# A change to a kernel

A Trainium2 kernel in Tile for eight cores. Each change is traced through the code before it is run; then its result is given, and at the end why.

## The inputs

From the reference program:

~~~python
D_MODEL = 1024
BATCH = 1
SEQ = 1024
DEPTH = 2
CHUNK = 64
Q_BLOCK = 2 * CHUNK
N_MIXERS = 2
CONV_WIDTH = 3
MIX_WIDTH = D_MODEL
SB_HEADS = 16
SB_HEAD_DIM = MIX_WIDTH // SB_HEADS
N_MEM = 256
MEM_HEADS = 4
MEM_HEAD_DIM = 128
MEM_WIDTH = MEM_HEADS * MEM_HEAD_DIM
IN_WIDTH = 3 * MIX_WIDTH + MEM_WIDTH
OUT_WIDTH = MIX_WIDTH + MEM_WIDTH
D_FF = -(-(8 * D_MODEL) // (3 * 256)) * 256
N_CONV_LAYERS = (DEPTH + N_MIXERS - 1) // N_MIXERS
EPS = 1e-6
kernel_name = "hybrid_shortconv_stickbreaking_memxattn"
_drawn_inputs = setup_float32
def setup_float32(seed: int = 0) -> dict:
    key = jax.random.key(0)
    ks = jax.random.split(key, 13)
    f32 = jnp.float32
    x = jax.random.normal(ks[0], (BATCH, SEQ, D_MODEL), f32)
    mem = jax.random.normal(ks[1], (BATCH, N_MEM, D_MODEL), f32)
    w_in = jax.random.normal(ks[2], (DEPTH, D_MODEL, IN_WIDTH), f32) * D_MODEL ** -0.5
    w_out = jax.random.normal(ks[3], (DEPTH, OUT_WIDTH, D_MODEL), f32) * OUT_WIDTH ** -0.5
    w_mem_kv = jax.random.normal(ks[4], (DEPTH, D_MODEL, 2 * MEM_WIDTH), f32) * D_MODEL ** -0.5
    w_conv = jax.random.normal(ks[5], (N_CONV_LAYERS, CONV_WIDTH, MIX_WIDTH), f32) * CONV_WIDTH ** -0.5
    w_ffn_in = jax.random.normal(ks[6], (DEPTH, D_MODEL, 2 * D_FF), f32) * D_MODEL ** -0.5
    w_ffn_out = jax.random.normal(ks[7], (DEPTH, D_FF, D_MODEL), f32) * D_FF ** -0.5
    g_mix = 1.0 + 0.02 * jax.random.normal(ks[8], (DEPTH, D_MODEL), f32)
    g_mem = 1.0 + 0.02 * jax.random.normal(ks[9], (DEPTH, D_MODEL), f32)
    g_ffn = 1.0 + 0.02 * jax.random.normal(ks[10], (DEPTH, D_MODEL), f32)
    g_q = 1.0 + 0.02 * jax.random.normal(ks[11], (DEPTH, MEM_HEAD_DIM), f32)
    g_k = 1.0 + 0.02 * jax.random.normal(ks[12], (DEPTH, MEM_HEAD_DIM), f32)
    return {"x": x, "mem": mem, "w_in": w_in, "w_out": w_out, "w_mem_kv": w_mem_kv,
            "w_conv": w_conv, "w_ffn_in": w_ffn_in, "w_ffn_out": w_ffn_out,
            "g_mix": g_mix, "g_mem": g_mem, "g_ffn": g_ffn, "g_q": g_q, "g_k": g_k}
def setup_float32(seed=0):
    import zlib
    import numpy as np
    out = dict(_drawn_inputs(seed))
    spreads = {}
    factors = {'g_mem': 8.0, 'g_ffn': 3.366, 'g_q': 8.0, 'g_k': 8.0}
    for name, (base, spread) in spreads.items():
        noise = np.random.default_rng([zlib.crc32(name.encode()), seed]).standard_normal(out[name].shape)
        drawn = base * np.exp(spread * noise) if base else spread * noise
        out[name] = __import__('jax').numpy.asarray(drawn.astype(out[name].dtype))
    for name, factor in factors.items():
        out[name] = (out[name] * factor).astype(out[name].dtype)
    return out
def setup_inputs():
    return {k: jnp.asarray(v).astype(jnp.bfloat16) for k, v in setup_float32(0).items()}
~~~

## The kernel

This version passes the check below.

~~~python
from concourse import mybir
import concourse.bass as bass
BF = mybir.dt.bfloat16
F32 = mybir.dt.float32
I32 = mybir.dt.int32
AF = mybir.ActivationFunctionType
ALU = mybir.AluOpType
AX = mybir.AxisListType
ALL = ("core_a", "core_b", "hbm")
EPS = 1e-6
NEG = -1e30
def input_shard_spec():
    return {
        "w_out": (None, None, ALL),
        "w_ffn_out": (None, None, ALL),
        "w_conv": (None, None, ALL),
    }
def kernel(tc, ins, outs):
    nc = tc.nc
    x, mem = ins["x"][0], ins["mem"][0]
    out = outs[0][0]
    pid = nc.partition_id()
    par = pid % 2
    head = pid // 2
    ch2 = nc.s_assert_within(pid + 16 - ((pid + 2) // 8) * 2, 16, 21,
                             skip_runtime_bounds_check_because="pid is in range(8), so the value is in 16..21")
    dv, ac, pe, gp, sp = nc.vector, nc.scalar, nc.tensor, nc.gpsimd, nc.sync
    with tc.sbuf_pool(name="wts", bufs=1) as wp, \
            tc.sbuf_pool(name="acts", bufs=1) as ap, \
            tc.sbuf_pool(name="work", bufs=2) as wk, \
            tc.psum_pool(name="psum", bufs=1) as pp:
        def acc(name="acc"):
            return pp.tile([128, 512], F32, name=name, tag="acc", bufs=5)
        def small(shape, dt, name="sm"):
            return pp.tile(shape, dt, name=name, tag="sm", bufs=3)
        xrt = ap.tile([128, 16, 512], BF, name="xrt")
        xr = [xrt[:, 8 * h:8 * h + 8, :] for h in range(2)]
        xv = xrt[:].rearrange("p a b -> p (a b)").rearrange("p (R k f) -> p R k f", R=8, k=8)
        x1 = [ap.tile([128, 8, 512], BF, name=f"x1{h}") for h in range(2)]
        hb = [[ap.tile([128, 8, 512], BF, name=f"hb{h}{t}") for t in range(3)] for h in range(2)]
        mx = [hb[h][0] for h in range(2)]
        mo = [hb[h][1][:].rearrange("p a b -> p (a b)").rearrange("p (t r f) -> p t r f", t=2, r=8) for h in range(2)]
        ssx = ap.tile([128, 8], F32, name="ssx")
        ssr = [[ap.tile([128, 8, 4], F32, name=f"ssr{h}{i}") for i in range(3)] for h in range(2)]
        def flat(t, lo, n):
            return t[:, lo:lo + n, :].rearrange("p a b -> p (a b)")
        identf = ap.tile([128, 128], F32, name="identf")
        ident = ap.tile([128, 128], BF, name="ident")
        negm = ap.tile([128, 128], BF, name="negm")
        ntri = ap.tile([128, 128], BF, name="ntri")
        nones = ap.tile([128, 128], BF, name="nones")
        onesb = ap.tile([128, 1], BF, name="onesb")
        c128 = ap.tile([128, 1], F32, name="c128")
        for t in (ident, identf):
            dv.memset(t[:], 0.0)
            gp.affine_select(t[:], t[:], pattern=[[-1, 128]], compare_op=ALU.not_equal, fill=1.0, base=0, channel_multiplier=1)
        warmact = wk.tile([128, 1], F32, name="warmact", tag="s4", bufs=2)
        dv.memset(warmact[:], 0.0)
        ac.activation(warmact[:], warmact[:], AF.Square)
        dv.memset(negm[:], 0.0)
        gp.affine_select(negm[:], negm[:], pattern=[[1, 128]], compare_op=ALU.is_gt, fill=NEG, base=0, channel_multiplier=-1)
        dv.memset(nones[:], -1.0)
        gp.affine_select(ntri[:], nones[:], pattern=[[-1, 128]], compare_op=ALU.is_ge, fill=0.0, base=0, channel_multiplier=1)
        dv.memset(onesb[:], 1.0 / 1024)
        nhalf = ap.tile([128, 8], F32, name="nhalf")
        dv.memset(nhalf[:], -0.5)
        dv.memset(c128[:], 1.0 / 128)
        xown = wk.tile([128, 512], F32, name="xown", tag="g1", bufs=2)[:].bitcast(BF)
        sp.dma_start(out=xown, in_=x[bass.ds(pid * 128, 128), :])
        grow = ap.tile([34, 128], BF, name="grow")
        ac.dma_start(out=grow[0:16, :], in_=ins["g_mem"].rearrange("l (k p) -> (l k) p", p=128))
        ac.dma_start(out=grow[16:24, :], in_=ins["g_mix"][0].rearrange("(k p) -> k p", p=128))
        ac.dma_start(out=grow[24:26, :], in_=ins["g_ffn"][:, bass.ds(pid * 128, 128)])
        ac.dma_start(out=grow[26:27, :], in_=ins["g_mix"][1:2, bass.ds(pid * 128, 128)])
        ac.dma_start(out=grow[27:29, :], in_=ins["g_q"][:, :])
        ac.dma_start(out=grow[29:31, :], in_=ins["g_k"][:, :])
        ac.dma_start(out=grow[31:34, :], in_=ins["w_conv"][0])
        shared = [xrt[:]] + [t[:] for t in x1 + hb[0] + hb[1] + ssr[0] + ssr[1] + [ssx]]
        NS = 40
        msched = tc.manual_schedule(engines={mybir.EngineType.PE, mybir.EngineType.Activation, mybir.EngineType.DVE, mybir.EngineType.SP, mybir.EngineType.Pool})
        msched.__enter__()
        cctx = tc.collective(replica_groups=[list(range(8))], shared_outs=shared, sems=NS)
        cc = cctx.__enter__()
        nsem = [0]
        def bcast(dst, src, pattern, mode="repeat"):
            s = cc.sems[nsem[0]]
            nsem[0] += 1
            inc = cc.remote_dma_broadcast_einops(dst, src, remote_sem=s, **{mode: pattern})
            cc.wait_inc(s, inc, acquire=[dst])
        def gate(t, src):
            dv.tensor_copy(t[:, 0, 0:1], src)
        def load_kv(l):
            raw = flat(hb[1][2], 4, 4).rearrange("p (k n) -> p k n", k=8) if l else \
                wk.tile([128, 8, 256], BF, name="kvraw", tag="kvraw", bufs=1)
            for s in range(2):
                sp.dma_start(
                    out=raw[:, :, s * 128:(s + 1) * 128],
                    in_=ins["w_mem_kv"][l][:, bass.ds(head * 128 + s * 512, 128)].rearrange("(k p) n -> p k n", p=128))
            return raw
        def load_q(l, t):
            sp.dma_start(out=t, in_=ins["w_in"][l][:, bass.ds(head * 128 + 3072, 128)].rearrange("(k p) n -> p k n", p=128))
        def load_in_part(l, t, s):
            sp.dma_start(out=t[:, :, s * 128:(s + 1) * 128],
                         in_=ins["w_in"][l][:, bass.ds(pid * 128 + s * 1024, 128)].rearrange("(k p) n -> p k n", p=128))
        def load_in(l, after=None):
            t = wp.tile([128, 8, 384], BF, name=f"win{l}")
            if after is not None:
                gate(t, after)
            for s in range(3):
                load_in_part(l, t, s)
            return t
        def load_out(l, after=None):
            t = wp.tile([128, 12, 128], BF, name=f"wout{l}")
            if after is not None:
                gate(t, after)
            sp.dma_start(out=t[:], in_=ins["w_out"][l].rearrange("(k p) n -> p k n", p=128))
            return t
        def load_f1(l, after=None):
            t = wp.tile([128, 8, 768], BF, name="wf1", tag="wf1")
            if after is not None:
                gate(t, after)
            for s in range(2):
                sp.dma_start(out=t[:, :, s * 256:(s + 1) * 256],
                             in_=ins["w_ffn_in"][l][:, bass.ds(pid * 256 + s * 2816, 256)].rearrange("(k p) n -> p k n", p=128))
            for s in range(2):
                sp.dma_start(out=t[:, :, 512 + s * 128:640 + s * 128],
                             in_=ins["w_ffn_in"][l][:, bass.ds(ch2 * 128 + s * 2816, 128)].rearrange("(k p) n -> p k n", p=128))
            return t
        def load_f2(l, after=None):
            t = wp.tile([128, 22, 128], BF, name="wf2", tag="wf2")
            if after is not None:
                gate(t, after)
            sp.dma_start(out=t[:], in_=ins["w_ffn_out"][l].rearrange("(k p) n -> p k n", p=128))
            return t
        def rsqrt(t, n, name):
            r = ap.tile([128, n], F32, name=name)
            gp.tensor_tensor(r[:], t, nhalf[:, :n], op=ALU.pow)
            return r
        def weave(*lists):
            lists = [list(x) for x in lists]
            while any(lists):
                for x in lists:
                    if x:
                        x.pop(0)()
        wz = wk.tile([128, 512], BF, name="wz", tag="mt", bufs=2)
        dv.memset(wz[:], 0.0)
        def warm(n):
            ps = acc("warm")
            for _ in range(n):
                pe.matmul(ps[:], wz[:, 0:128], wz[:], start=True, stop=True)
        warm(7)
        memT = ap.tile([128, 8, 256], BF, name="memT")
        mmean = ap.tile([128, 2], F32, name="mmean")
        kvs = {}
        def mem_T(t):
            tp = small([128, 8, 128], BF, "tpm")
            for k in range(8):
                pe.transpose(tp[:, k, :], memn[:, t, k * 128:(k + 1) * 128], ident[:])
            dv.tensor_copy(memT[:, :, t * 128:(t + 1) * 128], tp[:])
        def fold_tiles():
            return [wk.tile([128, 8, 256], BF, name=n, tag=n, bufs=1) for n in ("kvhi", "kvlo")]
        def fold_lo(l, raw, hi, lo, k):
            dv.scalar_tensor_tensor(lo[:, k, :], in0=raw[:, k, :], scalar=gmemf[:, l, k:k + 1], in1=hi[:, k, :], op0=ALU.mult, op1=ALU.subtract)
        def mem_kv(l, fold):
            vh = ap.tile([128, 2, 128], BF, name=f"vh{l}")
            vl = ap.tile([128, 2, 128], BF, name=f"vl{l}") if l == 0 else None
            khT = ap.tile([128, 256], F32, name=f"khT{l}")
            ks = ap.tile([128, 2], F32, name=f"ks{l}")
            kvs[l] = (khT, vh, vl)
            pss = []
            mm = [acc("kvps")[:, 0:256] if l else small([128, 256], F32, "kvps")[:] for t in range(2)]
            for i, w in enumerate(fold):
                for k in range(8):
                    for t in range(2):
                        pe.matmul(mm[t], memT[:, k, t * 128:(t + 1) * 128], w[:, k, :], start=i == 0 and k == 0, stop=i == 1 and k == 7)
                if i == 0:
                    yield
            yield
            for t in range(2):
                ps = mm[t]
                kv = wk.tile([128, 256], F32, name="kvf", tag="kvf", bufs=2)
                ac.copy(kv[:], ps)
                junk = wk.tile([128, 128], F32, name="junk2", tag="junk2", bufs=2)
                ac.activation(junk[:], kv[:, 0:128], AF.Square, scale=128 ** -0.5, accum_out=ks[:, t:t + 1])
                dv.tensor_scalar(vh[:, t, :], kv[:, 128:256], mrstd[:, t:t + 1], None, op0=ALU.mult)
                if l == 0:
                    dv.scalar_tensor_tensor(vl[:, t, :], in0=kv[:, 128:256], scalar=mrstd[:, t:t + 1], in1=vh[:, t, :],
                                            op0=ALU.mult, op1=ALU.subtract)
                pss.append(kv)
            yield
            gp.tensor_tensor(ks[:], ks[:], meps[:], op=ALU.add)
            rk = rsqrt(ks[:], 2, f"rk{l}")
            kns = []
            for t in range(2):
                kn = wk.tile([128, 128], F32, name="kn", tag="kn", bufs=2)
                dv.tensor_scalar(kn[:], pss[t][:, 0:128], rk[:, t:t + 1], None, op0=ALU.mult)
                kns.append(kn)
            yield
            for t in range(2):
                tp = small([128, 128], F32, "tpk")
                pe.transpose(tp[:], kns[t][:], identf[:])
                dv.tensor_scalar(khT[:, t * 128:(t + 1) * 128], tp[:], gqk[:, l:l + 1], None, op0=ALU.mult)
            yield
        xo = [ap.tile([128, 512], F32, name=f"xo{h}") for h in range(2)]
        xog = [ap.tile([128, 512], F32, name=f"xog{h}") for h in range(2)]
        def split_cols(cols):
            hl = wk.tile([128, 2, 4], BF, name="hl", tag="hl", bufs=2)
            dv.tensor_copy(hl[:, 0, :], cols[:, 0:4])
            dv.tensor_tensor(hl[:, 1, :], cols[:, 0:4], hl[:, 0, :], op=ALU.subtract)
            return hl
        def spread_hl(hl, name):
            ps = small([128, 512], F32, "spr")
            for t in range(4):
                for i in range(2):
                    pe.matmul(ps[:, t * 128:(t + 1) * 128], hl[:, i, t:t + 1].to_broadcast([128, 128]), ident[:],
                              start=i == 0, stop=i == 1)
            b = wk.tile([128, 512], F32, name=name, tag="rb", bufs=3)
            ac.copy(b[:], ps[:])
            return b
        def spread(cols, name):
            return spread_hl(split_cols(cols), name)
        def recv_stats(h, i):
            ss = wk.tile([128, 4], F32, name="ss4", tag="ss4", bufs=2)
            dv.tensor_reduce(ss[:], ssr[h][i][:].rearrange("p r t -> p t r"), axis=AX.X, op=ALU.add)
            m = ap.tile([128, 4], F32, name=f"m_{i}{h}")
            gp.tensor_scalar(m[:], ss[:], EPS, None, op0=ALU.add)
            return m, rsqrt(m[:], 4, f"r_{i}{h}")
        def xq_copy(l, h):
            if l == 0:
                xq = flat(hb[h][2], 0, 4).rearrange("p (t k f) -> p t k f", t=2, k=8)
                gp.tensor_copy(xq, xv[:, bass.ds(par * 2 + 4 * h, 2), :, :])
                return [xq[:, :, k, :] for k in range(8)]
            xq = wk.tile([128, 8, 256], BF, name="xq", tag="xq", bufs=1)
            dv.tensor_copy(xq[:], xr[h][:, :, bass.ds(par * 256, 256)])
            return [xq[:, k, :] for k in range(8)]
        def qproj(ws, xq):
            q = acc("q")
            n = 0
            for w in ws:
                for k in range(8):
                    pe.matmul(q[:, 0:256], w[:, k, :], xq[k], start=n == 0, stop=n == 8 * len(ws) - 1)
                    n += 1
            return q
        def q_evac0(q, qf, sq, h):
            c = slice(256 * h, 256 * h + 256)
            ac.copy(qf[:, c], q[:, 0:256])
            ac.activation(sq[:, c], q[:, 0:256], AF.Square)
            return qf[:, c], sq[:, c]
        def q_evac(q):
            qf = wk.tile([128, 256], F32, name="qf", tag="qf", bufs=1)
            ac.copy(qf[:], q[:, 0:256])
            sq = wk.tile([128, 256], F32, name="sqq", tag="sqq", bufs=1)
            ac.activation(sq[:], q[:, 0:256], AF.Square)
            return qf, sq
        def memattn(l, h, qq, m):
            khT, vh, _ = kvs[l]
            qf, sq = qq
            mp = small([128, 2], F32, "mp")
            for t in range(2):
                pe.matmul(mp[:, t:t + 1], sq[:, t * 128:(t + 1) * 128], c128[:], start=True, stop=True)
            s = small([128, 2, 256], F32, "sc")
            for t in range(2):
                pe.matmul(s[:, t, :], qf[:, t * 128:(t + 1) * 128], khT[:], start=True, stop=True)
            tt = wk.tile([128, 2], F32, name="tt", tag="tt", bufs=2)
            dv.scalar_tensor_tensor(tt[:], in0=m[:, bass.ds(par * 2, 2)], scalar=EPS, in1=mp[:], op0=ALU.mult, op1=ALU.add)
            rq = rsqrt(tt[:], 2, f"rq{l}{h}")
            mxs = wk.tile([128, 2], F32, name="mxs", tag="mxs", bufs=2)
            dv.reduce_max(mxs[:], s[:], axis=AX.X)
            nb = wk.tile([128, 2], F32, name="nb", tag="nb", bufs=2)
            dv.scalar_tensor_tensor(nb[:], in0=mxs[:], scalar=-1.0, in1=rq[:], op0=ALU.mult, op1=ALU.mult)
            p32 = wk.tile([128, 2, 256], F32, name="p32", tag="p32", bufs=1)
            sm = wk.tile([128, 2], F32, name="sm", tag="smx", bufs=2)
            for t in range(2):
                ac.activation(p32[:, t, :], s[:, t, :], AF.Exp, bias=nb[:, t:t + 1], scale=rq[:, t:t + 1], accum_out=sm[:, t:t + 1])
            yield
            rs = wk.tile([128, 2], F32, name="rs", tag="rs", bufs=2)
            dv.reciprocal(rs[:], sm[:])
            pb = wk.tile([128, 2, 256], BF, name="pb", tag="pb", bufs=1)
            for t in range(2):
                dv.tensor_scalar(pb[:, t, :], p32[:, t, :], rs[:, t:t + 1], None, op0=ALU.mult)
            yield
            tp = small([128, 2, 256], BF, "tpp")
            for t in range(2):
                for j in range(2):
                    pe.transpose(tp[:, j, t * 128:(t + 1) * 128], pb[:, t, j * 128:(j + 1) * 128], ident[:])
            pT = wk.tile([128, 2, 256], BF, name="pT", tag="pT", bufs=1)
            dv.tensor_copy(pT[:], tp[:])
            yield
            o = small([128, 256], F32, "o")
            for j in range(2):
                pe.matmul(o[:], vh[:, j, :], pT[:, j, :], start=j == 0, stop=j == 1)
            ms = wk.tile([128, 256], BF, name="ms1", tag="ms", bufs=2)
            ac.copy(ms[:], o[:])
            bcast(mo[h][:, 0], ms[:], "R p f -> S p R f")
            yield
        def memattn0(q, m):
            khT, vh, vl = kvs[0]
            mp = small([128, 4], F32, "mp")
            s = []
            for h in range(2):
                qf, sq = q[h]
                for t in range(2):
                    pe.matmul(mp[:, 2 * h + t:2 * h + t + 1], sq[:, t * 128:(t + 1) * 128], c128[:], start=True, stop=True)
            tt = wk.tile([128, 4], F32, name="tt0", tag="tt0", bufs=1)
            mxs = wk.tile([128, 4], F32, name="mxs0", tag="mxs0", bufs=1)
            nb = wk.tile([128, 4], F32, name="nb0", tag="nb0", bufs=1)
            sm = wk.tile([128, 4], F32, name="sm0", tag="sm0", bufs=1)
            rs = wk.tile([128, 4], F32, name="rs0", tag="rs0", bufs=1)
            for h in range(2):
                dv.scalar_tensor_tensor(tt[:, 2 * h:2 * h + 2], in0=m[:, bass.ds(par * 2 + 4 * h, 2)], scalar=EPS,
                                        in1=mp[:, 2 * h:2 * h + 2], op0=ALU.mult, op1=ALU.add)
            rq = rsqrt(tt[:], 4, "rq0")
            for h in range(2):
                sc = small([128, 2, 256], F32, "sc")
                s.append(sc)
                for t in range(2):
                    pe.matmul(sc[:, t, :], q[h][0][:, t * 128:(t + 1) * 128], khT[:], start=True, stop=True)
                dv.reduce_max(mxs[:, 2 * h:2 * h + 2], sc[:], axis=AX.X)
            yield
            dv.scalar_tensor_tensor(nb[:], in0=mxs[:], scalar=-1.0, in1=rq[:], op0=ALU.mult, op1=ALU.mult)
            p32 = [wk.tile([128, 2, 256], F32, name="p320", tag="g1", bufs=2) for h in range(2)]
            for h in range(2):
                for t in range(2):
                    c = slice(2 * h + t, 2 * h + t + 1)
                    ac.activation(p32[h][:, t, :], s[h][:, t, :], AF.Exp, bias=nb[:, c], scale=rq[:, c], accum_out=sm[:, c])
            yield
            pb = [wk.tile([128, 2, 256], BF, name="pb0", tag="hh", bufs=3) for h in range(2)]
            for h in range(2):
                dv.reciprocal(rs[:, 2 * h:2 * h + 2], sm[:, 2 * h:2 * h + 2])
                for t in range(2):
                    dv.tensor_scalar(pb[h][:, t, :], p32[h][:, t, :], rs[:, 2 * h + t:2 * h + t + 1], None, op0=ALU.mult)
            yield
            for h in range(2):
                tp = small([128, 2, 256], BF, "tpp")
                for t in range(2):
                    for j in range(2):
                        pe.transpose(tp[:, j, t * 128:(t + 1) * 128], pb[h][:, t, j * 128:(j + 1) * 128], ident[:])
                pT = wk.tile([128, 2, 256], BF, name="pT0", tag="snd", bufs=2)
                dv.tensor_copy(pT[:], tp[:])
                yield
                o = small([128, 256], F32, "o")
                n = 0
                for v in (vh, vl):
                    for j in range(2):
                        pe.matmul(o[:], v[:, j, :], pT[:, j, :], start=n == 0, stop=n == 3)
                        n += 1
                ms = wk.tile([128, 2, 256], BF, name="ms0", tag="ms", bufs=2)
                ac.copy(ms[:, 0, :], o[:])
                dv.tensor_tensor(ms[:, 1, :], o[:], ms[:, 0, :], op=ALU.subtract)
                bcast(mo[h], ms[:], "R p t f -> S p t R f")
                yield
        def proj(h, w, s, rhs):
            ps = acc()
            for k in range(8):
                pe.matmul(ps[:], w[:, k, s * 128:(s + 1) * 128], rhs(h, k), start=k == 0, stop=k == 7)
            return ps
        def from_x0(h, k):
            return xv[:, 4 * h:4 * h + 4, k, :]
        def from_xr(h, k):
            return xr[h][:, k, :]
        def from_x1(h, k):
            return x1[h][:, k, :]
        def outproj(l, h, cell):
            ps = cell["ps"] = acc()
            nm = 2 if l == 0 else 1
            for k in range(8):
                pe.matmul(ps[:], wout[l][:, k, :], mx[h][:, k, :], start=k == 0, stop=False)
            yield
            for i in range(nm):
                for k in range(4):
                    pe.matmul(ps[:], wout[l][:, 8 + k, :], mo[h][:, i, 2 * k:2 * k + 2, :], start=False, stop=i == nm - 1 and k == 3)
            yield
        def residual(h, cell, gi, gnext, dst, i):
            ps = cell["ps"]
            snd = wk.tile([128, 512], BF, name="snd", tag="snd", bufs=2)
            dv.scalar_tensor_tensor(snd[:], in0=ps[:], scalar=gf[:, gi:gi + 1], in1=xog[h][:], op0=ALU.mult, op1=ALU.add)
            bcast(dst[h][:], snd[:], "R p f -> S p R f")
            dv.tensor_tensor(xo[h][:], ps[:], xo[h][:], op=ALU.add)
            sq = wk.tile([128, 512], BF, name="sq", tag="sq", bufs=2)
            ac.activation(sq[:], xo[h][:], AF.Square)
            if gnext is not None:
                ac.activation(xog[h][:], xo[h][:], AF.Copy, scale=gf[:, gnext:gnext + 1])
            yield
            mp = small([128, 4], F32, "ssp")
            for t in range(4):
                pe.matmul(mp[:, t:t + 1], sq[:, t * 128:(t + 1) * 128], onesb[:], start=True, stop=True)
            s4 = wk.tile([128, 4], F32, name="s4", tag="s4", bufs=2)
            dv.tensor_copy(s4[:], mp[:])
            bcast(ssr[h][i][:], s4[:], "R p f -> S p R f")
            yield
        rbs = {}
        def ffn_in(l, h, i):
            cols = [(0, 2), (1, 3), (4, 5)]
            for t in range(3):
                g = proj(h, wf1[l], cols[t][0], from_x1)
                yield
                u = proj(h, wf1[l], cols[t][1], from_x1)
                if t == 0:
                    rbs[h] = spread(recv_stats(h, i)[1], f"rb_{l}{h}")
                rb = rbs[h]
                g1 = wk.tile([128, 512], F32, name="g1", tag="g1", bufs=2)
                dv.tensor_tensor(g1[:], g[:], rb[:], op=ALU.mult)
                s = wk.tile([128, 512], F32, name="s", tag="silu", bufs=2)
                ac.activation(s[:], g1[:], AF.Silu)
                u1 = wk.tile([128, 512], F32, name="u1", tag="u1", bufs=2)
                dv.tensor_tensor(u1[:], u[:], rb[:], op=ALU.mult)
                hh = wk.tile([128, 512], BF, name="hh", tag="hh", bufs=3)
                dv.tensor_tensor(hh[:], s[:], u1[:], op=ALU.mult)
                bcast(hb[h][t][:], hh[:], "R p f -> S p R f")
                yield
        def ffn_out(l, h, cell, c0=0, c1=512):
            ps = cell["ps"] = acc()
            parts = [(2 * r + t, t, r) for t in range(2) for r in range(8)] + [(16 + r, 2, r) for r in range(6)]
            for n, (c, t, r) in enumerate(parts):
                if n in (8, 16):
                    yield
                pe.matmul(ps[:, 0:c1 - c0], wf2[l][:, c, :], hb[h][t][:, r, c0:c1], start=n == 0, stop=n == 21)
            yield
        def run(g, n=None):
            i = 0
            for _ in g:
                i += 1
                if i == n:
                    return
        halo = ap.tile([128, 2, 2], F32, name="halo")
        dv.memset(halo[:, 0, :], 0.0)
        win0 = wp.tile([128, 8, 384], BF, name="win0")
        for i in range(2):
            load_in_part(0, win0, i)
        xs = flat(x1[0], 4, 2).rearrange("p (k f) -> p k f", k=8)
        sx = wk.tile([128, 1], F32, name="sx", tag="s4", bufs=2)
        ac.activation(flat(x1[1], 2, 2), xown, AF.Square, scale=1.0 / 32, accum_out=sx[:])
        tp = small([128, 8, 128], BF, "tpx")
        for k in range(8):
            pe.transpose(tp[:, k, :], xown[:, k * 128:(k + 1) * 128], ident[:])
        for i in range(2):
            dv.tensor_copy(xs[:, 4 * i:4 * i + 4, :], tp[:, 4 * i:4 * i + 4, :])
            bcast(xv[:, :, 4 * i:4 * i + 4, :], xs[:, 4 * i:4 * i + 4, :], "R p k f -> S p R k f")
            if i == 0:
                bcast(ssx[:].unsqueeze(2), sx[:], "R p f -> S p R f")
        gate(win0[:, :, 256:384], xs[:, 4, 0:1])
        load_in_part(0, win0, 2)
        memx = wk.tile([128, 4, 512], BF, name="memx", tag="extra", bufs=1)
        memn = flat(memx, 0, 4).rearrange("p (t d) -> p t d", t=2)
        sp.dma_start(out=memn, in_=mem.rearrange("(t p) d -> p t d", p=128))
        kvraw0 = load_kv(0)
        wq0r = flat(hb[0][2], 4, 2).rearrange("p (k n) -> p k n", k=8)
        load_q(0, wq0r)
        kvraw1 = load_kv(1)
        wout = [load_out(0)]
        wf1 = [load_f1(0)]
        wf2 = [load_f2(0)]
        tp = small([128, 34], BF, "tpg")
        pe.transpose(tp[:], grow[:], ident[0:34, 0:34])
        gall = ap.tile([128, 34], F32, name="gall")
        dv.tensor_copy(gall[:], tp[:])
        gmemf = gall[:, 0:16].rearrange("p (l k) -> p l k", l=2)
        gmixf, gf, wcf = gall[:, 16:24], gall[:, 24:27], gall[:, 31:34]
        warm(10)
        for k in range(8):
            dv.tensor_scalar(win0[:, k, 0:256], win0[:, k, 0:256], gmixf[:, k:k + 1], None, op0=ALU.mult)
        for k in range(8):
            dv.tensor_scalar(win0[:, k, 256:384], win0[:, k, 256:384], gmixf[:, k:k + 1], None, op0=ALU.mult)
        gqk = ap.tile([128, 2], F32, name="gqk")
        dv.scalar_tensor_tensor(gqk[:], in0=gall[:, 27:29], scalar=128 ** -0.5, in1=gall[:, 29:31], op0=ALU.mult, op1=ALU.mult)
        P = {}
        def pj(h, s, i):
            if i == 0:
                P[h, s] = acc()
            for k in range(4 * i, 4 * i + 4):
                pe.matmul(P[h, s][:], win0[:, k, s * 128:(s + 1) * 128], from_x0(h, k), start=k == 0, stop=k == 7)
        for i in range(2):
            for h in range(2):
                pj(h, 0, i)
                pj(h, 1, i)
        mall = ap.tile([128, 8], F32, name="m_x")
        gp.tensor_scalar(mall[:], ssx[:], EPS, None, op0=ALU.add)
        rall = rsqrt(mall[:], 8, "r_x")
        xq = [xq_copy(0, h) for h in range(2)]
        hl = [split_cols(rall[:, 4 * h:4 * h + 4]) for h in range(2)]
        def spread0(h):
            ps = small([128, 512], F32, "spr")
            for t in range(4):
                for i in range(2):
                    pe.matmul(ps[:, t * 128:(t + 1) * 128], hl[h][:, i, t:t + 1].to_broadcast([128, 128]), ident[:],
                              start=i == 0, stop=i == 1)
            rb2, rb = [flat(x1[h], 2 * i, 2).bitcast(F32) for i in range(2)]
            ac.copy(rb, ps[:])
            ac.activation(rb2, ps[:], AF.Square)
            return rb, rb2
        conv = {}
        def conv_a(h, r):
            rb, rb2 = r
            b = flat(x1[h], 4, 2).bitcast(F32)
            t1 = rb2
            dv.tensor_tensor(t1, P[h, 1][:], rb2, op=ALU.mult)
            y = wk.tile([128, 514], F32, name="y", tag="y", bufs=1)
            dv.tensor_copy(y[:, 0:2], halo[:, h, :])
            dv.tensor_tensor(y[:, 2:514], P[h, 2][:], t1, op=ALU.mult)
            if h == 0:
                dv.tensor_copy(halo[:, 1, :], y[:, 512:514])
            dv.tensor_tensor(b, P[h, 0][:], rb, op=ALU.mult)
            c = flat(x1[h], 6, 2).bitcast(F32)
            ac.activation(c, y[:, 2:514], AF.Copy, scale=wcf[:, 2:3])
            conv[h] = (y, b, c)
        def conv_b(h):
            y, b, c = conv[h]
            dv.scalar_tensor_tensor(c, in0=y[:, 1:513], scalar=wcf[:, 1:2], in1=c, op0=ALU.mult, op1=ALU.add)
            dv.scalar_tensor_tensor(c, in0=y[:, 0:512], scalar=wcf[:, 0:1], in1=c, op0=ALU.mult, op1=ALU.add)
            mt = wk.tile([128, 512], BF, name="mt", tag="mt", bufs=2)
            dv.tensor_tensor(mt[:], c, b, op=ALU.mult)
            bcast(mx[h][:], mt[:], "R p f -> S p R f")
        def keep(h):
            dv.tensor_copy(xo[h][:].rearrange("p (t f) -> p t f", t=4).unsqueeze(2), xv[:, 4 * h:4 * h + 4, bass.ds(pid, 1), :])
            ac.activation(xog[h][:], xo[h][:], AF.Copy, scale=gf[:, 0:1])
        mem_T(0)
        mem_T(1)
        for t in range(2):
            junk = flat(x1[1], 4 + 2 * t, 2)
            ac.activation(junk, memn[:, t, :], AF.Square, scale=1.0 / 32, accum_out=mmean[:, t:t + 1])
        gp.tensor_scalar(mmean[:], mmean[:], EPS, None, op0=ALU.add)
        mrstd = rsqrt(mmean[:], 2, "mrstd")
        meps = ap.tile([128, 2], F32, name="meps")
        gp.tensor_scalar(meps[:], mmean[:], EPS, None, op0=ALU.mult)
        pj(0, 2, 0)
        pj(0, 2, 1)
        r0 = spread0(0)
        hi0, lo0 = fold_tiles()
        for k in range(0, 8, 2):
            ac.activation(hi0[:, k, :], kvraw0[:, k, :], AF.Copy, scale=gmemf[:, 0, k:k + 1])
        for k in range(1, 8, 2):
            dv.tensor_scalar(hi0[:, k, :], kvraw0[:, k, :], gmemf[:, 0, k:k + 1], None, op0=ALU.mult)
        for k in (1, 3, 5, 7, 0, 2, 4, 6):
            fold_lo(0, kvraw0, hi0, lo0, k)
        conv_a(0, r0)
        pj(1, 2, 0)
        pj(1, 2, 1)
        wq0 = [wp.tile([128, 8, 128], BF, name=f"wq0{i}") for i in range(2)]
        for k in range(8):
            ac.activation(wq0[0][:, k, :], wq0r[:, k, :], AF.Copy, scale=gmixf[:, k:k + 1])
        g_kv0 = mem_kv(0, (hi0, lo0))
        next(g_kv0)
        r1 = spread0(1)
        next(g_kv0)
        for k in range(8):
            dv.scalar_tensor_tensor(wq0[1][:, k, :], in0=wq0r[:, k, :], scalar=gmixf[:, k:k + 1], in1=wq0[0][:, k, :],
                                    op0=ALU.mult, op1=ALU.subtract)
        next(g_kv0)
        conv_b(0)
        qf = wk.tile([128, 512], F32, name="qf0", tag="u1", bufs=2)
        sq = wk.tile([128, 512], F32, name="sq0", tag="u1", bufs=2)
        qs = []
        q0 = qproj(wq0, xq[0])
        qs.append(q_evac0(q0, qf, sq, 0))
        conv_a(1, r1)
        q1 = qproj(wq0, xq[1])
        next(g_kv0)
        next(g_kv0)
        qs.append(q_evac0(q1, qf, sq, 1))
        hi1, lo1 = fold_tiles()
        ma = memattn0(qs, mall)
        next(ma)
        conv_b(1)
        for k in range(8):
            ac.activation(hi1[:, k, :], kvraw1[:, k, :], AF.Copy, scale=gmemf[:, 1, k:k + 1])
        next(ma)
        ca, cb = {}, {}
        oa, ob = outproj(0, 0, ca), outproj(0, 1, cb)
        next(oa)
        for k in range(4):
            fold_lo(1, kvraw1, hi1, lo1, k)
        next(ma)
        g_kv1 = mem_kv(1, (hi1, lo1))
        next(g_kv1)
        next(ma)
        next(ma)
        next(ma)
        next(ma)
        for h in range(2):
            keep(h)
        for k in range(4, 8):
            fold_lo(1, kvraw1, hi1, lo1, k)
        next(ob)
        next(g_kv1)
        msched.__exit__(None, None, None)
        msched = tc.manual_schedule(engines={mybir.EngineType.PE, mybir.EngineType.SP})
        msched.__enter__()
        next(oa)
        ra = residual(0, ca, 0, 2, x1, 0)
        next(ra)
        next(g_kv1)
        next(g_kv1)
        next(ra)
        next(ob)
        rbb = residual(1, cb, 0, 2, x1, 0)
        next(rbb)
        win1 = load_in(1, after=xo[1][:, 0:1])
        wq1 = wp.tile([128, 8, 128], BF, name="wq1")
        load_q(1, wq1[:])
        next(g_kv1)
        fa = ffn_in(0, 0, 0)
        next(fa)
        next(rbb)
        run(fa)
        wout.append(load_out(1, after=xo[1][:, 0:1]))
        fb = ffn_in(0, 1, 0)
        run(fb, 3)
        ca, cb = {}, {}
        run(ffn_out(0, 0, ca))
        ra = residual(0, ca, 2, 1, xr, 1)
        next(ra)
        next(fb)
        next(ra)
        run(fb)
        ob = ffn_out(0, 1, cb)
        qp = wk.tile([128, 2, 512], BF, name="qp", tag="kvhi", bufs=1)
        kTt = wk.tile([128, 2, 512], BF, name="kT", tag="kvlo", bufs=1)
        vvt = wk.tile([128, 2, 8, 128], BF, name="vv", tag="kvraw", bufs=1)
        gp.memset(vvt[:], 0.0)
        qT = [qp[:, h, :] for h in range(2)]
        kT = [kTt[:, h, :] for h in range(2)]
        vv = [vvt[:, a, :, :] for a in range(2)]
        def in1(h):
            qq = qproj([wq1], xq_copy(1, h))
            q = q_evac(qq)
            yield
            qs = proj(h, win1, 0, from_xr)
            m, r = recv_stats(h, 1)
            rb = spread(r, f"rb_1{h}")
            dv.scalar_tensor_tensor(qT[h], in0=qs[:], scalar=0.125, in1=rb[:], op0=ALU.mult, op1=ALU.mult)
            yield
            ks = proj(h, win1, 1, from_xr)
            dv.tensor_tensor(kT[h], ks[:], rb[:], op=ALU.mult)
            yield
            ma = memattn(1, h, q, m)
            next(ma)
            next(ma)
            yield ma, q
            vp = acc("vp")
            for t in range(4):
                for k in range(8):
                    pe.matmul(vp[:, t * 128:(t + 1) * 128], xr[h][:, k, t * 128:(t + 1) * 128], win1[:, k, 256:384],
                              start=k == 0, stop=k == 7)
            for t in range(4):
                for a in range(2):
                    dv.tensor_scalar(vv[a][:, 4 * h + t, 64 * a:64 * a + 64], vp[:, t * 128 + 64 * a:t * 128 + 64 * a + 64],
                                     r[:, t:t + 1], None, op0=ALU.mult)
            yield
        def attn(h):
            nj = 4 * h + 4
            lo = [max(0, j * 128 - h * 512) for j in range(nj)] + [512]
            diag = [j >= 4 * h for j in range(nj)]
            spt, R = {}, {}
            slots = [t[:, i, :] for t in ([hb[h][2], x1[h]] + ([xr[1]] if h else [])) for i in range(8)]
            if h:
                extra = wk.tile([128, 4, 512], BF, name="extra", tag="extra", bufs=1)
                slots += [extra[:, i, :] for i in range(4)]
            def zmm(pss, j, last):
                for a in range(2):
                    sl = slice(64 * a, 64 * a + 64)
                    pe.matmul(pss[a][:, lo[j]:512], kT[j // 4][sl, (j % 4) * 128:(j % 4) * 128 + 128], qT[h][sl, lo[j]:512],
                              start=True, stop=last and not diag[j])
                if diag[j]:
                    for a in range(2):
                        pe.matmul(pss[a][:, lo[j]:lo[j] + 128], ident[:], negm[:], start=False, stop=last)
            for j in reversed(range(nj)):
                pss = [acc("z") for a in range(2)]
                zmm(pss, j, True)
                for a in range(2):
                    ps = pss[a]
                    s = slots.pop(0)
                    ac.activation(s[:, lo[j]:512], ps[:, lo[j]:512], AF.Softplus)
                    spt[a, j] = s
                    if j == nj - 1:
                        R[a, j] = None
                    elif j == nj - 2:
                        R[a, j] = spt[a, j + 1]
                    else:
                        r = slots.pop(0)
                        w0, w1 = lo[j + 1], lo[j + 2]
                        if w1 > w0:
                            gp.tensor_copy(r[:, w0:w1], spt[a, j + 1][:, w0:w1])
                        dv.tensor_tensor(r[:, w1:512], R[a, j + 1][:, w1:512], spt[a, j + 1][:, w1:512], op=ALU.add)
                        R[a, j] = r
                yield
            o = pp.tile([128, 512], F32, name="ao", tag="acc", bufs=5)
            order = list(range(4 * h, nj)) + list(reversed(range(4 * h)))
            units = [(a, j) for j in order for a in range(2)]
            pend = []
            def av(n):
                at, a, j = pend.pop(0)
                pe.matmul(o[:, lo[j]:512], vv[a][:, j, :], at[:, lo[j]:512], start=n == 0, stop=n == 2 * nj - 1)
            for n, (a, j) in enumerate(units):
                if a == 0:
                    pss = [acc("z2") for _ in range(2)]
                    zmm(pss, j, False)
                ps = pss[a]
                more = R[a, j] is not None
                pe.matmul(ps[:, lo[j]:512], ntri[:], spt[a, j][:, lo[j]:512], start=False, stop=not more)
                if more:
                    pe.matmul(ps[:, lo[j + 1]:512], nones[:], R[a, j][:, lo[j + 1]:512], start=False, stop=True)
                at = wk.tile([128, 512], BF, name="at", tag="at", bufs=3)
                ac.activation(at[:, lo[j]:512], ps[:, lo[j]:512], AF.Exp)
                pend.append((at, a, j))
                if n >= 2:
                    av(n - 2)
                if n % 2:
                    yield
            for n in (2 * nj - 2, 2 * nj - 1):
                av(n)
            mt = wk.tile([128, 512], BF, name="mt", tag="mt", bufs=2)
            dv.tensor_copy(mt[:], o[:])
            bcast(mx[h][:], mt[:], "R p f -> S p R f")
        next(ob)
        ia = in1(0)
        run(ia, 3)
        next(ob)
        next(ob)
        rbb = residual(1, cb, 2, 1, xr, 1)
        next(rbb)
        ma, _ = next(ia)
        at0 = attn(0)
        run(at0, 2)
        next(ia)
        next(rbb)
        run(at0, 2)
        next(ma)
        next(ma)
        ib = in1(1)
        next(ib)
        next(at0)
        next(ib)
        run(at0)
        next(ib)
        mb, q = next(ib)
        wf1.append(load_f1(1, after=q[0][:, 0:1]))
        at1 = attn(1)
        run(at1, 2)
        next(ib)
        run(at1, 2)
        ca, cb = {}, {}
        oa = outproj(1, 0, ca)
        next(oa)
        run(at1, 2)
        next(oa)
        ra = residual(0, ca, 1, None, x1, 2)
        next(ra)
        wf2.append(load_f2(1, after=xo[0][:, 0:1]))
        next(mb)
        run(at1, 2)
        next(mb)
        next(ra)
        run(at1)
        fa = ffn_in(1, 0, 2)
        run(fa, 3)
        run(outproj(1, 1, cb))
        rbb = residual(1, cb, 1, None, x1, 2)
        next(rbb)
        next(fa)
        next(rbb)
        run(fa)
        fb = ffn_in(1, 1, 2)
        run(fb, 4)
        tp = small([128, 4, 128], F32, "tpxo")
        for t in range(4):
            pe.transpose(tp[:, t, :], xo[1][:, t * 128:(t + 1) * 128], identf[:])
        xot = wk.tile([128, 4, 128], F32, name="xot", tag="rb", bufs=3)
        dv.tensor_copy(xot[:], tp[:])
        def send_out(h, t0, ft, nt):
            fin = flat(xr[h], 2 * t0, 2 * nt)
            bcast(fin.rearrange("p (t r f) -> p t r f", t=nt, r=8), ft[:], "R p t f -> S p t R f")
            r0 = h * 512 + t0 * 128
            sp.dma_start(out=out[r0:r0 + nt * 128, :].rearrange("(t p) f -> p t f", p=128),
                         in_=fin.rearrange("p (t f) -> p t f", t=nt))
        def final_tok(t0, nt):
            ps = [acc() for _ in range(nt)]
            parts = [(2 * r + t, t, r) for t in range(2) for r in range(8)] + [(16 + r, 2, r) for r in range(6)]
            def mm(i, lo, hi):
                c0 = (t0 + i) * 128
                for n in range(lo, hi):
                    c, t, r = parts[n]
                    pe.matmul(ps[i][:, 0:128], hb[1][t][:, r, c0:c0 + 128], wf2[1][:, c, :], start=n == 0, stop=n == 21)
            for i in range(nt):
                mm(i, 0, 16)
            yield
            ft = wk.tile([128, nt, 128], BF, name="ft", tag="mt", bufs=2)
            for i in range(nt):
                mm(i, 16, 22)
                dv.tensor_tensor(ft[:, i, :], ps[i][:, 0:128], xot[:, t0 + i, :], op=ALU.add)
            send_out(1, t0, ft, nt)
        run(ffn_out(1, 0, ca))
        xf = wk.tile([128, 512], BF, name="xf", tag="snd", bufs=2)
        dv.tensor_tensor(xf[:], ca["ps"][:], xo[0][:], op=ALU.add)
        next(fb)
        tp = small([128, 4, 128], BF, "tpf")
        for t in range(4):
            pe.transpose(tp[:, t, :], xf[:, t * 128:(t + 1) * 128], ident[:])
        ft = wk.tile([128, 4, 128], BF, name="ft", tag="sq", bufs=2)
        dv.tensor_copy(ft[:], tp[:])
        send_out(0, 0, ft, 4)
        next(fb)
        fts = [final_tok(0, 2), final_tok(2, 1), final_tok(3, 1)]
        for f in fts:
            next(f)
        for f in fts:
            run(f)
        cctx.__exit__(None, None, None)
        msched.__exit__(None, None, None)
~~~

## The check

Each version is built for the chip and then run in the instruction-level simulator with its race detector on. The run must end, and the outputs must be finite and agree with the reference within bounds. A version can fail by a data race, a semaphore race, a deadlock, NaN or inf, wrong values, a read of memory that it has not written, or a refusal by the build. The simulator fills memory that was never written with NaN and refuses most reads of bytes that still belong to an earlier tile. Tile gives a tile its slot at its first write; tiles of one tag take their slots in the order in which the code first writes them, while other ready work may be reordered; a deadlock over slots is found when the kernel is built.

## Change 1, to the kernel above

~~~diff
--- before.py
+++ after.py
@@ -466,13 +466,12 @@
         P = {}
         def pj(h, s, i):
             if i == 0:
-                P[h, s] = acc()
+                P[h, s] = acc() if (h, s) != (1, 2) else small([128, 512], F32, "p12")
             for k in range(4 * i, 4 * i + 4):
                 pe.matmul(P[h, s][:], win0[:, k, s * 128:(s + 1) * 128], from_x0(h, k), start=k == 0, stop=k == 7)
-        for i in range(2):
-            for h in range(2):
-                pj(h, 0, i)
-                pj(h, 1, i)
+        for h, i in ((0, 0), (1, 0), (0, 1)):
+            pj(h, 0, i)
+            pj(h, 1, i)
         mall = ap.tile([128, 8], F32, name="m_x")
         gp.tensor_scalar(mall[:], ssx[:], EPS, None, op0=ALU.add)
         rall = rsqrt(mall[:], 8, "r_x")
@@ -494,7 +493,7 @@
             b = flat(x1[h], 4, 2).bitcast(F32)
             t1 = rb2
             dv.tensor_tensor(t1, P[h, 1][:], rb2, op=ALU.mult)
-            y = wk.tile([128, 514], F32, name="y", tag="y", bufs=1)
+            y = wk.tile([128, 514], F32, name="y", tag="y", bufs=2)
             dv.tensor_copy(y[:, 0:2], halo[:, h, :])
             dv.tensor_tensor(y[:, 2:514], P[h, 2][:], t1, op=ALU.mult)
             if h == 0:
@@ -515,6 +514,8 @@
             ac.activation(xog[h][:], xo[h][:], AF.Copy, scale=gf[:, 0:1])
         mem_T(0)
         mem_T(1)
+        pj(1, 0, 1)
+        pj(1, 1, 1)
         for t in range(2):
             junk = flat(x1[1], 4 + 2 * t, 2)
             ac.activation(junk, memn[:, t, :], AF.Square, scale=1.0 / 32, accum_out=mmean[:, t:t + 1])
@@ -522,56 +523,58 @@
         mrstd = rsqrt(mmean[:], 2, "mrstd")
         meps = ap.tile([128, 2], F32, name="meps")
         gp.tensor_scalar(meps[:], mmean[:], EPS, None, op0=ALU.mult)
-        pj(0, 2, 0)
-        pj(0, 2, 1)
-        r0 = spread0(0)
-        hi0, lo0 = fold_tiles()
+        hi0, lo0 = [wk.tile([128, 8, 256], BF, name=n, tag=n, bufs=1) for n in ("kvhi", "kvlo")]
         for k in range(0, 8, 2):
             ac.activation(hi0[:, k, :], kvraw0[:, k, :], AF.Copy, scale=gmemf[:, 0, k:k + 1])
         for k in range(1, 8, 2):
             dv.tensor_scalar(hi0[:, k, :], kvraw0[:, k, :], gmemf[:, 0, k:k + 1], None, op0=ALU.mult)
         for k in (1, 3, 5, 7, 0, 2, 4, 6):
             fold_lo(0, kvraw0, hi0, lo0, k)
+        pj(0, 2, 0)
+        pj(0, 2, 1)
+        r0 = spread0(0)
+        wq0 = [wp.tile([128, 8, 128], BF, name=f"wq0{i}") for i in range(2)]
+        for k in range(8):
+            ac.activation(wq0[0][:, k, :], wq0r[:, k, :], AF.Copy, scale=gmixf[:, k:k + 1])
         conv_a(0, r0)
         pj(1, 2, 0)
         pj(1, 2, 1)
-        wq0 = [wp.tile([128, 8, 128], BF, name=f"wq0{i}") for i in range(2)]
-        for k in range(8):
-            ac.activation(wq0[0][:, k, :], wq0r[:, k, :], AF.Copy, scale=gmixf[:, k:k + 1])
-        g_kv0 = mem_kv(0, (hi0, lo0))
-        next(g_kv0)
         r1 = spread0(1)
-        next(g_kv0)
         for k in range(8):
             dv.scalar_tensor_tensor(wq0[1][:, k, :], in0=wq0r[:, k, :], scalar=gmixf[:, k:k + 1], in1=wq0[0][:, k, :],
                                     op0=ALU.mult, op1=ALU.subtract)
+        g_kv0 = mem_kv(0, (hi0, lo0))
         next(g_kv0)
-        conv_b(0)
+        hi1 = wk.tile([128, 4, 512], BF, name="hi1", tag="extra", bufs=1)
+        hi1 = flat(hi1, 0, 4).rearrange("p (k n) -> p k n", k=8)
+        for k in range(8):
+            ac.activation(hi1[:, k, :], kvraw1[:, k, :], AF.Copy, scale=gmemf[:, 1, k:k + 1])
+        next(g_kv0)
+        conv_a(1, r1)
+        next(g_kv0)
         qf = wk.tile([128, 512], F32, name="qf0", tag="u1", bufs=2)
         sq = wk.tile([128, 512], F32, name="sq0", tag="u1", bufs=2)
         qs = []
         q0 = qproj(wq0, xq[0])
         qs.append(q_evac0(q0, qf, sq, 0))
-        conv_a(1, r1)
         q1 = qproj(wq0, xq[1])
         next(g_kv0)
         next(g_kv0)
+        conv_b(0)
+        conv_b(1)
         qs.append(q_evac0(q1, qf, sq, 1))
-        hi1, lo1 = fold_tiles()
+        lo1 = wk.tile([128, 8, 256], BF, name="kvlo1", tag="kvlo", bufs=1)
         ma = memattn0(qs, mall)
         next(ma)
-        conv_b(1)
-        for k in range(8):
-            ac.activation(hi1[:, k, :], kvraw1[:, k, :], AF.Copy, scale=gmemf[:, 1, k:k + 1])
         next(ma)
+        for k in range(4):
+            fold_lo(1, kvraw1, hi1, lo1, k)
+        g_kv1 = mem_kv(1, (hi1, lo1))
+        next(g_kv1)
         ca, cb = {}, {}
         oa, ob = outproj(0, 0, ca), outproj(0, 1, cb)
         next(oa)
-        for k in range(4):
-            fold_lo(1, kvraw1, hi1, lo1, k)
         next(ma)
-        g_kv1 = mem_kv(1, (hi1, lo1))
-        next(g_kv1)
         next(ma)
         next(ma)
         next(ma)
~~~

### Trace

1. The diff, hunk by hunk.
   - `pj`: `P[1,2]` moves from PSUM tag `acc` (5 buffers) to `sm` (3 buffers) as `p12` [128,512] F32. The projection loop now runs (0,0), (1,0), (0,1) only.
   - `conv_a`: tag `y` goes from `bufs=1` to `bufs=2`.
   - After `mem_T(1)`: `pj(1, 0, 1)` and `pj(1, 1, 1)` are added.
   - `hi0, lo0` are written inline. The fold of layer 0 moves before `pj(0,2,*)`, and `wq0[0]` before `conv_a(0, r0)`.
   - `wq0[1]` moves before `mem_kv(0)`, and `r1` before its first `next`.
   - `hi1` is now in tag `extra`, written after the first `next(g_kv0)`. `lo1` is alone in tag `kvlo`.
   - `conv_a(1)` moves before the third `next(g_kv0)`. `conv_b(0)` and `conv_b(1)` run together after the fifth.
   - `fold_lo(1)` for k 0..3 and the first `next(g_kv1)` come before `next(oa)`.

2. Projection order. `pj(h,s,0)` allocates and runs k 0..3 with `start=k == 0`; `pj(h,s,1)` runs k 4..7 with `stop=k == 7`. The loop trips give P00, P01 (k 0..3), P10, P11 (k 0..3), P00, P01 (k 4..7); the added lines finish P10 and P11. Each (h,s) gets both halves exactly once. Does an interleaved group clear another group's written bits? The Trainium skill's PSUM page says the first matmul clears bits over its whole bank. Each group has its own [128,512] F32 tile, a full 2 KiB bank, so none is cleared. `conv_a(1)`, the first reader of P10 and P11, is later in the code. Closed.

3. `acc` slots, five. Two `warm` tiles have only PE accessors and come first. Then P00, P01, P10, P11, P02 are live, exactly five. The next `acc` is q0. Before it, on DVE, `conv_a(0, r0)` reads P01, P02, P00 and `conv_a(1, r1)` reads P11, P10. Neither needs q0, so slots free. Then q0, q1, two `kvps` of layer 1 and `ca` make five; `cb` takes q0's slot, freed by `q_evac0` on ACT. All evacuations precede. Closed.

4. `sm` slots, three, with all engines held in program order. First writes: tpx, tpg, tpm, tpm, spr(h=0), p12, spr(h=1), kvps, kvps, tpk, tpk, mp, sc, sc. Can `p12`, live until `conv_a(1)`, starve the two `kvps`? Earlier tpm tiles are freed by `dv.tensor_copy(memT...)`. At p12, spr(0) has its two ACT reads ahead. At spr(1) the third slot is a released tpm. kvps #1 takes spr(0)'s slot, kvps #2 spr(1)'s, after `ac.copy(rb, ps[:])` and the Square of `r1`, both written before the `next(g_kv0)`. So p12 + kvps + kvps = 3 fits.

5. Who then frees p12? `dv.tensor_tensor(y[:, 2:514], P[h, 2][:], t1, ...)` in `conv_a(1, r1)`, placed after the second `next(g_kv0)`, whose body is only PE matmuls. It needs P11, P12, P10, `rb2` and `halo[:, 1, :]`, all written earlier. The third `next` frees the kvps with `ac.copy(kv[:], ps)`. The tpk tiles come in the fifth `next`. mp, sc, sc follow tpk, whose DVE readers precede. No cycle among PE, ACT and DVE appears.

6. Generator counts. `mem_kv` yields after hi matmuls, lo matmuls, evacuation, kn, khT: five; the new code calls `next(g_kv0)` once, once, once, then twice: five. `memattn0` has 3 + 2·2 = 7 yields; the calls are one, one, one after `next(oa)`, then four: seven. `g_kv1` keeps its first call before the remaining `fold_lo(1)`; that call reads only `hi1`, and the second call, reading `lo1`, still follows k 4..7. Closed.

7. `hi1`. `flat(hi1, 0, 4)` gives [128,2048], rearranged to [128,8,256], the shape `mem_kv` reads. The previous tenant of `extra` is `memx`; its readers are the `mem_T` transposes and the two ACT Squares into `junk`, both earlier. The next tenant, `extra` in `attn(1)`, comes after all `mem_kv(1)` matmuls. The ACT copies of `kvraw1` write all eight k before `fold_lo(1)` reads `hi1`. `lo1` follows `lo0` in `kvlo`; the last reader of `lo0` is the second `next(g_kv0)`, earlier. `kvhi` keeps `hi0` until `qp`. Closed.

8. `y`. Both convolutions' first halves now run before `conv_b(0)`, so y(0) must outlive the writing of y(1): `bufs=2` supplies that. `conv[0]` and `conv[1]` hold separate b and c in x1[0] and x1[1], rows 4..8. `spread0(1)` writes only x1[1] rows 0..4; the `junk` Squares write x1[1] rows 4..8, earlier on ACT. `halo[:, 1, :]` is copied in `conv_a(0)` before `conv_a(1)` reads it. Nothing overwrites h=0's operands.

9. Space, because one more y buffer is 2056 B, 2080 padded to 32 B. `acts`: shared tiles 81920 + stats 800 + constants 1888 + memT and mmean 4128 + kv tiles 3648 + xo/xog 8192 + halo/gall/gqk 224 + 21 small tiles 672 = 101472. `wts`: win 12288, wout 6144, wf1 12288, wf2 5632, wq 6144 = 42496. `work` without y:
   - s4 64, g1 4096, kvraw 4096, mt 2048, kvhi and kvlo 8192: 18496.
   - kvf 2048, junk2 1024, kn 1024, hl 64, rb 6144, ss4 64, xq 4096: 14464.
   - qf and sqq 2048, five pairs of columns 320, p32 2048, pb and pT 2048, ms 2048, five columns 160: 8672.
   - hh 3072, snd 2048, sq 2048, silu 4096, u1 4096, at 3072, extra 4096: 22528.
   That is 64160, plus y 4160 = 68320. Total 212288 against about 208 KiB: about 500 B remain. The Trainium skill's SBUF page calls the limit about 208 KiB, so an unseen reservation above that margin would refuse the build; no printed line shows one. PSUM stays 5 + 3 = 8 banks.

10. Remote writes. Broadcast order stays mx[0], mx[1], mo[0], mo[1], the same on every core, so semaphore indices agree. Could a peer overwrite x1[h] while it is still scratch? A peer's `residual` into x1[h] needs this core's mx[h], which `conv_b(h)` sends only after `mt` consumed c and b. Peers write hb[1][2], home of `kvraw1`, only in the FFN, after this core's x1[1] broadcast; the folds of `kvraw1` are written before that and `hi1` is now earlier. mx[0] and mx[1] (hb[h][0]) are never local scratch. Closed.

11. Other moved reads. `wq0[1]` reads `wq0[0]` on DVE after the ACT copies; `qproj` reads both after that. `conv_a(0)`'s ACT copy of c sits behind `wq0[0]`, which needs only `wq0r` and `gmixf`. The fold, ahead of `conv_a(0)` on DVE as before, needs `kvraw0` and the gains, neither of which waits on the convolution. `next(oa)` on PE waits for all cores' mx[0], which no core withholds behind that wait.

12. Weighing: the riskiest new access is `p12` in the three-slot `sm` tag beside two `kvps`; it closes because `spread0(1)`'s ACT reads precede the kvps and `conv_a(1, r1)` needs nothing behind them. The remaining doubt is the narrow margin of SBUF. The forecast is a pass.

Verdict before the run: it passes the check (chance of passing: 85 in 100).

### Result

The version passed the check.

## Why change 1 passed

A near version deadlocked:

~~~text
concourse.bass_interp.DeadlockException: Deadlock detected!
Tile y_470 (needed by I-471, InstTensorCopy from kernel.py::497) is waiting for a slot of tag 'y' (without tag= or offset=, a tile's tag is its name) of pool 'work' (bufs=1); all of that tag's slots are held by y_388.
If the tiles on a line above must be live at the same time, raise bufs= for their tag or give some of them another tag.
Core 0, ins I-472, InstTensorTensor from kernel.py::498 deadlocked waiting for instruction I-471, InstTensorCopy from kernel.py::497 to start in instruction I-472
[cut]
~~~

From that version to this one:

~~~diff
--- before.py
+++ after.py
@@ -494,5 +494,5 @@
             t1 = rb2
             dv.tensor_tensor(t1, P[h, 1][:], rb2, op=ALU.mult)
-            y = wk.tile([128, 514], F32, name="y", tag="y", bufs=1)
+            y = wk.tile([128, 514], F32, name="y", tag="y", bufs=2)
             dv.tensor_copy(y[:, 0:2], halo[:, h, :])
             dv.tensor_tensor(y[:, 2:514], P[h, 2][:], t1, op=ALU.mult)
~~~

The weak place is tag `y`. The change writes `conv_a(1, r1)` before `conv_b(0)`, so `y` of half 0, which `conv_b(0)` still reads through `in0=y[:, 1:513]` and `in0=y[:, 0:512]`, must live while `dv.tensor_copy(y[:, 0:2], halo[:, h, :])` first writes `y` of half 1. Both readers and that copy are DVE instructions, and `msched` holds DVE in the written order.

With one slot, the copy waits for a release that depends on DVE instructions behind it. That is the near version's message: `y_470`, needed by the InstTensorCopy I-471, waits for a slot of tag 'y' with `bufs=1`, all held by `y_388`; I-472, the InstTensorTensor behind it, waits for I-471. The only line that differs is `name="y", tag="y", bufs=2`, which gives half 1 its own slot.

In the kernel before the change `bufs=1` sufficed because `conv_b(0)` stood before `conv_a(1, r1)`. The deciding rule, that a tile takes a slot at its first write and waits until one is released, is the check's; the message shows it at work.

The other slot risk, `p12` beside two `kvps` in the three `sm` buffers, closes: `ac.copy(rb, ps[:])` and the Square of `spread0(1)`, which free the `spr` tiles, are written before the `kvps`, and `conv_a(1, r1)` needs only earlier writes.

On a chip. No chip run of this version is shown, and a pass in the simulator leaves that open.

The trace in hindsight. Step 8 decided it: "`bufs=2` supplies that", which the near version's deadlock confirms. Step 4 rightly closes the `sm` tag. Step 7 stands: no other writer of tag `extra` lies between `hi1` and the `extra` of `attn(1)`. Step 9's "stats 800" holds: `ssx` is 32 bytes and six `ssr` tiles of 128 make 768. The build settles the doubt of step 9: the second `y` buffer fits. That doubt rested on a possible unseen reservation.

To carry over. When a change moves a tile's next first write ahead of the last readers of the earlier tile of its tag, on an engine held in program order, count the tiles live together against that tag's `bufs`.
